# Window attention phase: key splitting scheduled closer to use, first quad split per key/value head, and the output staging clear moved into the tile loop

A Trainium2 kernel in raw Bass, reviewed for correctness before it was run.

## The reference

~~~python
import math
import jax, jax.numpy as jnp
from jax import lax
import numpy as np
D_MODEL = 1024
BATCH = 1
SEQ = 2048
DEPTH = 1
CHUNK = 64
N_META = 16
PREFIX_LEN = 128
HEAD_DIM = 64
A_HEADS = 8
A_KV_HEADS = 2
A_GROUP = A_HEADS // A_KV_HEADS
WINDOW = 128
WINDOW_CHUNKS = WINDOW // CHUNK
B_HEADS = 8
Q_BLOCK = 128
D_MIX = (A_HEADS + B_HEADS) * HEAD_DIM
N_BUCKETS = 32
MAX_DISTANCE = 128
N_GROUPS = 4
EXPERTS_PER_GROUP = 8
N_EXPERTS = N_GROUPS * EXPERTS_PER_GROUP
TOP_K_IN_GROUP = 2
D_EXPERT = 512
MOE_BLOCK = 128
LN_EPS = 1e-5
DN_ALPHA = (2 * DEPTH) ** 0.25
DN_BETA = (8 * DEPTH) ** -0.25
N_IN = 2 * A_HEADS * 0 + A_HEADS * HEAD_DIM + 2 * A_KV_HEADS * HEAD_DIM + 3 * B_HEADS * HEAD_DIM + B_HEADS
kernel_name = "hybrid_swa_sink_fox_hmoe_block"
def layer_norm(x, g, b):
    xf = x.astype(jnp.float32)
    mu = jnp.mean(xf, -1, keepdims=True)
    var = jnp.mean(jnp.square(xf - mu), -1, keepdims=True)
    y = (xf - mu) * lax.rsqrt(var + LN_EPS)
    return (y * g.astype(jnp.float32) + b.astype(jnp.float32)).astype(x.dtype)
def t5_bucket(rel):
    half = N_BUCKETS // 2
    max_exact = half // 2
    n = jnp.abs(rel)
    nf = jnp.maximum(n, 1).astype(jnp.float32)
    large = max_exact + (jnp.log(nf / max_exact) / math.log(MAX_DISTANCE / max_exact)
                         * (half - max_exact)).astype(jnp.int32)
    large = jnp.minimum(large, half - 1)
    return jnp.where(rel > 0, half, 0) + jnp.where(n < max_exact, n, large)
def chunk_band(t):
    lead, ncp = t.shape[0], t.shape[1]
    meta = jnp.broadcast_to(t[:, :1, :N_META], (lead, ncp, N_META) + t.shape[3:])
    segs = [meta]
    for j in range(WINDOW_CHUNKS - 1, 0, -1):
        segs.append(jnp.concatenate([jnp.zeros_like(t[:, :j]), t[:, :-j]], axis=1))
    segs.append(t)
    return jnp.concatenate(segs, axis=2)
def to_padded(t):
    filler = jnp.zeros((t.shape[0], PREFIX_LEN - N_META) + t.shape[2:], t.dtype)
    return jnp.concatenate([t[:, :N_META], filler, t[:, N_META:]], axis=1)
def from_padded(t):
    return jnp.concatenate([t[:, :N_META], t[:, PREFIX_LEN:]], axis=1)
def sliding_sink_attention(q, k, v, sinks, rel_bias, pos, key_real):
    b, lp, _ = q.shape
    ncp = lp // CHUNK
    qc = q.reshape(b, ncp, CHUNK, A_KV_HEADS, A_GROUP, HEAD_DIM)
    kb = chunk_band(k.reshape(b, ncp, CHUNK, A_KV_HEADS, HEAD_DIM))
    vb = chunk_band(v.reshape(b, ncp, CHUNK, A_KV_HEADS, HEAD_DIM))
    kbl = kb.shape[2]
    s = jnp.einsum('bcqhgd,bckhd->bchgqk', qc, kb).astype(jnp.float32) * (HEAD_DIM ** -0.5)
    qpos = pos.reshape(ncp, CHUNK)
    kpos = chunk_band(qpos[None])[0]
    bucket = t5_bucket(kpos[:, None, :] - qpos[:, :, None])
    bias = rel_bias.astype(jnp.float32)[bucket]
    bias = bias.reshape(ncp, CHUNK, kbl, A_KV_HEADS, A_GROUP).transpose(0, 3, 4, 1, 2)
    kmask = chunk_band(key_real.reshape(1, ncp, CHUNK))[0].at[:, :N_META].set(True)
    s = jnp.where(kmask[None, :, None, None, None, :], s + bias[None], -jnp.inf)
    sink = jnp.broadcast_to(sinks.astype(jnp.float32).reshape(1, 1, A_KV_HEADS, A_GROUP, 1, 1),
                            s.shape[:-1] + (1,))
    p = jax.nn.softmax(jnp.concatenate([s, sink], axis=-1), axis=-1)[..., :-1]
    o = jnp.einsum('bchgqk,bckhd->bcqhgd', p.astype(v.dtype), vb)
    return o.reshape(b, lp, A_HEADS * HEAD_DIM)
def forgetting_attention(q, k, v, log_f, key_valid):
    b, lp, _ = q.shape
    q = q.reshape(b, lp, B_HEADS, HEAD_DIM)
    k = k.reshape(b, lp, B_HEADS, HEAD_DIM)
    v = v.reshape(b, lp, B_HEADS, HEAD_DIM)
    cum = jnp.swapaxes(jnp.cumsum(log_f, axis=1), 1, 2)
    idx = jnp.arange(lp)
    outs = []
    for i in range(lp // Q_BLOCK):
        lo, hi = i * Q_BLOCK, (i + 1) * Q_BLOCK
        s = jnp.einsum('bqhd,bkhd->bhqk', q[:, lo:hi], k[:, :hi]).astype(jnp.float32) * (HEAD_DIM ** -0.5)
        s = s + cum[:, :, lo:hi, None] - cum[:, :, None, :hi]
        mask = (idx[None, :hi] <= idx[lo:hi, None]) & key_valid[None, :hi]
        p = jax.nn.softmax(jnp.where(mask, s, -jnp.inf), axis=-1)
        outs.append(jnp.einsum('bhqk,bkhd->bqhd', p.astype(v.dtype), v[:, :hi]))
    return jnp.concatenate(outs, axis=1).reshape(b, lp, B_HEADS * HEAD_DIM)
def hierarchical_moe(h, w_rg, b_rg, w_re, b_re, w_e_gate, w_e_up, w_e_down):
    b, l, d = h.shape
    xt = h.reshape(-1, d)
    m = xt.shape[0]
    xf = xt.astype(jnp.float32)
    g_logits = xf @ w_rg.astype(jnp.float32) + b_rg.astype(jnp.float32)
    g_prob = jax.nn.softmax(g_logits, axis=-1)
    g_idx = jnp.argmax(g_logits, axis=-1)
    g_w = jnp.take_along_axis(g_prob, g_idx[:, None], axis=1)
    e_logits = (xf @ w_re.astype(jnp.float32) + b_re.astype(jnp.float32)).reshape(m, N_GROUPS, EXPERTS_PER_GROUP)
    e_sel = jnp.take_along_axis(e_logits, g_idx[:, None, None], axis=1)[:, 0]
    top_v, top_i = lax.top_k(e_sel, TOP_K_IN_GROUP)
    gate = jax.nn.softmax(top_v, axis=-1) * g_w
    expert = g_idx[:, None].astype(jnp.int32) * EXPERTS_PER_GROUP + top_i.astype(jnp.int32)
    n_assign = m * TOP_K_IN_GROUP
    flat_e = expert.reshape(-1)
    flat_tok = jnp.repeat(jnp.arange(m, dtype=jnp.int32), TOP_K_IN_GROUP)
    flat_g = gate.reshape(-1).astype(h.dtype)
    order = jnp.argsort(flat_e)
    se = flat_e[order]
    counts = jnp.bincount(flat_e, length=N_EXPERTS)
    padded = (counts + MOE_BLOCK - 1) // MOE_BLOCK * MOE_BLOCK
    start = jnp.cumsum(counts) - counts
    pend = jnp.cumsum(padded)
    pstart = pend - padded
    dest = pstart[se] + jnp.arange(n_assign, dtype=jnp.int32) - start[se]
    nb = (n_assign + N_EXPERTS * (MOE_BLOCK - 1) + MOE_BLOCK - 1) // MOE_BLOCK
    prows = nb * MOE_BLOCK
    row_tok = jnp.zeros((prows,), jnp.int32).at[dest].set(flat_tok[order])
    row_g = jnp.zeros((prows,), h.dtype).at[dest].set(flat_g[order])
    blk_e = jnp.minimum(jnp.searchsorted(pend, jnp.arange(nb, dtype=jnp.int32) * MOE_BLOCK, side='right'),
                        N_EXPERTS - 1)
    xs = xt[row_tok].reshape(nb, MOE_BLOCK, d)
    def expert_block(args):
        xb, e = args
        hid = jax.nn.silu(xb @ w_e_gate[e]) * (xb @ w_e_up[e])
        return hid @ w_e_down[e]
    ys = lax.map(expert_block, (xs, blk_e))
    y = jnp.zeros_like(xt).at[row_tok].add(ys.reshape(prows, d) * row_g[:, None])
    return y.reshape(b, l, d)
def setup_inputs(seed: int = 0) -> dict:
    key = jax.random.key(seed)
    ks = jax.random.split(key, 24)
    f32 = jnp.float32
    def nrm(k, shape, scale):
        return jax.random.normal(k, shape, f32) * scale
    return {
        'x': nrm(ks[0], (BATCH, SEQ, D_MODEL), 1.0),
        'meta': nrm(ks[1], (N_META, D_MODEL), 1.0),
        'ln_in_g': 1.0 + nrm(ks[2], (D_MODEL,), 0.02),
        'ln_in_b': nrm(ks[3], (D_MODEL,), 0.02),
        'rel_bias': nrm(ks[4], (N_BUCKETS, A_HEADS), 0.5),
        'w_in': nrm(ks[5], (DEPTH, D_MODEL, N_IN), D_MODEL ** -0.5),
        'b_f': jnp.linspace(1.0, 6.0, B_HEADS, dtype=f32)[None, :] + nrm(ks[6], (DEPTH, B_HEADS), 0.1),
        'sinks': nrm(ks[7], (DEPTH, A_HEADS), 0.5),
        'w_o': nrm(ks[8], (DEPTH, D_MIX, D_MODEL), D_MIX ** -0.5 * DN_BETA),
        'ln1_g': 1.0 + nrm(ks[9], (DEPTH, D_MODEL), 0.02),
        'ln1_b': nrm(ks[10], (DEPTH, D_MODEL), 0.02),
        'w_rg': nrm(ks[11], (DEPTH, D_MODEL, N_GROUPS), D_MODEL ** -0.5),
        'b_rg': nrm(ks[12], (DEPTH, N_GROUPS), 0.01),
        'w_re': nrm(ks[13], (DEPTH, D_MODEL, N_EXPERTS), D_MODEL ** -0.5),
        'b_re': nrm(ks[14], (DEPTH, N_EXPERTS), 0.01),
        'w_e_gate': nrm(ks[15], (DEPTH, N_EXPERTS, D_MODEL, D_EXPERT), D_MODEL ** -0.5),
        'w_e_up': nrm(ks[16], (DEPTH, N_EXPERTS, D_MODEL, D_EXPERT), D_MODEL ** -0.5),
        'w_e_down': nrm(ks[17], (DEPTH, N_EXPERTS, D_EXPERT, D_MODEL), D_EXPERT ** -0.5 * DN_BETA),
        'ln2_g': 1.0 + nrm(ks[18], (DEPTH, D_MODEL), 0.02),
        'ln2_b': nrm(ks[19], (DEPTH, D_MODEL), 0.02),
    }
def reference(x, meta, ln_in_g, ln_in_b, rel_bias, w_in, b_f, sinks, w_o, ln1_g, ln1_b,
              w_rg, b_rg, w_re, b_re, w_e_gate, w_e_up, w_e_down, ln2_g, ln2_b):
    b, s, d = x.shape
    h = jnp.concatenate([jnp.broadcast_to(meta.astype(x.dtype)[None], (b, N_META, d)), x], axis=1)
    h = layer_norm(h, ln_in_g, ln_in_b)
    lp = PREFIX_LEN + s
    idx = jnp.arange(lp, dtype=jnp.int32)
    is_meta = idx < N_META
    is_real = idx >= PREFIX_LEN
    key_valid = is_meta | is_real
    pos = jnp.where(is_real, idx - (PREFIX_LEN - N_META), jnp.where(is_meta, idx, 0))
    sizes = [A_HEADS * HEAD_DIM, A_KV_HEADS * HEAD_DIM, A_KV_HEADS * HEAD_DIM,
             B_HEADS * HEAD_DIM, B_HEADS * HEAD_DIM, B_HEADS * HEAD_DIM, B_HEADS]
    splits = [int(c) for c in np.cumsum(sizes)[:-1]]
    for l in range(DEPTH):
        proj = h @ w_in[l]
        qa, ka, va, qb, kb, vb, fb = jnp.split(proj, splits, axis=-1)
        log_f = jax.nn.log_sigmoid(fb.astype(jnp.float32) + b_f[l].astype(jnp.float32))
        o_a = sliding_sink_attention(to_padded(qa), to_padded(ka), to_padded(va),
                                     sinks[l], rel_bias, pos, is_real)
        o_b = forgetting_attention(to_padded(qb), to_padded(kb), to_padded(vb),
                                   to_padded(log_f), key_valid)
        mix = from_padded(jnp.concatenate([o_a, o_b], axis=-1)) @ w_o[l]
        h = layer_norm(DN_ALPHA * h + mix, ln1_g[l], ln1_b[l])
        ffn = hierarchical_moe(h, w_rg[l], b_rg[l], w_re[l], b_re[l],
                               w_e_gate[l], w_e_up[l], w_e_down[l])
        h = layer_norm(DN_ALPHA * h + ffn, ln2_g[l], ln2_b[l])
    return h[:, N_META:]
_drawn_inputs = setup_inputs
def setup_inputs(seed=0):
    import zlib
    import numpy as np
    out = dict(_drawn_inputs(seed))
    spreads = {}
    factors = {'meta': 8.022,
     'sinks': 64.0,
     'b_rg': 7.108,
     'b_re': 19.711,
     'ln2_g': 8.469,
     'ln2_b': 8.271}
    for name, (base, spread) in spreads.items():
        noise = np.random.default_rng([zlib.crc32(name.encode()), seed]).standard_normal(out[name].shape)
        drawn = base * np.exp(spread * noise) if base else spread * noise
        out[name] = __import__('jax').numpy.asarray(drawn.astype(out[name].dtype))
    for name, factor in factors.items():
        out[name] = (out[name] * factor).astype(out[name].dtype)
    return out
~~~

## The kernel before

This version passed the check below.

Parts that the change does not touch are left out, as marked.

~~~python
import math
from contextlib import ExitStack
import concourse.bass as bass
from concourse import mybir
ALU = mybir.AluOpType
ACT = mybir.ActivationFunctionType
AX = mybir.AxisListType
F32 = mybir.dt.float32
F32R = mybir.dt.float32r
I32 = mybir.dt.int32
U32 = mybir.dt.uint32
P = 128
D = 1024
KT = D // P
SEQ = 2048
META = 16
TOK = SEQ + META
TILES = SEQ // P
HD = 64
A_HEADS = 8
A_KV = 2
B_HEADS = 8
HEADS = A_HEADS + B_HEADS
CHUNK = 64
N_BUCKETS = 32
MAX_DISTANCE = 128
N_IN = (A_HEADS + 2 * A_KV + 3 * B_HEADS) * HD + B_HEADS
SCALE = HD ** -0.5
EPS = 1e-5
ALPHA = 2 ** 0.25
N_GROUPS = 4
PER_GROUP = 8
N_EXPERTS = N_GROUPS * PER_GROUP
D_EXPERT = 512
NEG = -1e30
SBT = 512
SBS = SEQ // SBT
CHUNKS = (N_IN - B_HEADS) // P
Q_CHUNKS = [0, 1, 2, 3, 6, 7, 8, 9]
K_CHUNKS = [4, 10, 11, 12, 13]
V_CHUNKS = [5, 14, 15, 16, 17]
QK_CHUNKS = sorted(Q_CHUNKS + K_CHUNKS)
GROUP_CHUNKS = 3
GROUPS = CHUNKS // GROUP_CHUNKS
BIAS_R0 = P + 2 * CHUNK - 65
BIAS_TAB = 320
RAW = TOK + SEQ + (TILES + 1) * HD
W_AHEAD = RAW // D
# ... lines 49 to 52 left out
class Space:
# ... lines 54 to 57 left out
    def sb(self, name, shape, dt=F32):
        return self.ctx.enter_context(self.nc.sbuf_tensor(f"{self.phase}_{name}", shape, dt))
    def ps(self, name, shape, dt=F32):
        return self.ctx.enter_context(self.nc.psum_tensor(f"{self.phase}_{name}", shape, dt))
    def sem(self, name):
        self.cleared.append(self.nc.alloc_semaphore(name=f"{self.phase}_{name}"))
# ... lines 64 to 68 left out
    def pool_dma_sem(self, name):
        return self.sems.enter_context(self.nc.semaphore(f"{self.phase}_{name}"))
def row_broadcast(ap, parts):
    return bass.AP(ap.tensor, ap.offset, [[0, parts]] + [list(x) for x in ap.ap])
WINDOW_PAD = CHUNK - META
WINDOW_SPAN = META + CHUNK + P
WINDOW_QUAD = 4
WINDOW_FIRST = WINDOW_PAD + WINDOW_QUAD * P + META
WINDOW_QUERIES = 3
WINDOW_VALUES = 4
WIDE = (A_KV * WINDOW_FIRST + WINDOW_QUERIES * A_HEADS * P + 2 * WINDOW_VALUES * A_KV * (HD + 1)
# ... lines 80 to 126 left out
def phase_project(nc, sems, ident, t, gates, ahead):
    with ExitStack() as ctx:
        m = Space(nc, ctx, "proj", sems)
        V_COLS = (1 + 4) * P
        VW = V_COLS + B_HEADS
        V_HALF = VW // 2
        GW = 2 * P
        SLOTS = 6
# ... lines 135 to 195 left out
        META_N = 4
        W_PIECES = 4
        QK = len(QK_CHUNKS)
        CHUNK_GROUPS = [(0, 1), (2, 3), (4,), (6, 7), (8, 9), (10, 11), (12, 13)]
        GROUPS = len(CHUNK_GROUPS)
        GATE_AT = 1
        NORM_AT = {0: 0, 3: 1, 7: 2, 10: 3}
        TURN_AT = {3: 0, 6: 1}
# ... lines 204 to 246 left out
        def _(sp):
            def load_x(n):
                src = t["meta"] if n == META_N else t["x"][0, (n - (n > META_N)) * P:(n - (n > META_N) + 1) * P, :]
                rows = META if n == META_N else P
                wait(sp, normed, n - 1)
                sp.dma_start(xt[0:rows, n % 2], src).then_inc(x_in[n % 2], 16)
            def load_wv(piece):
                wait(sp, w_split, piece - 1)
                ks = slice(2 * piece, 2 * piece + 2)
                dst = w_raw[:, piece % 2, 0:2 * VW].rearrange("p (k n) -> p k n", n=VW)
                src = t["w_in"][0].rearrange("(k p) n -> p k n", p=P)[:, ks]
                sp.dma_start(dst[:, :, 0:P], src[:, :, V_CHUNKS[0] * P:(V_CHUNKS[0] + 1) * P]).then_inc(w_in[piece % 2], 16)
                sp.dma_start(dst[:, :, P:VW], src[:, :, V_CHUNKS[1] * P:N_IN]).then_inc(w_in[piece % 2], 16)
            def load_w(G):
                chunks = CHUNK_GROUPS[G % GROUPS]
# ... lines 262 to 284 left out
            for sb in range(SBS):
                for i in range(QK):
                    if sb + 1 < SBS and i in NORM_AT:
                        load_x(tile_n(4 * (sb + 1) + NORM_AT[i]))
                    if starts_group(i):
                        G = group_of(sb, i) + 2
# ... lines 291 to 293 left out
            for i in range(2):
                sp.wait_ge(h_stored[i], 16 * sum(1 for n in range(TILES + 1) if n % 2 == i and n != META_N))
            sp.wait_ge(table_stored, 16)
            load_biases(sp, t, ahead)
            for i in range(3):
                sp.wait_ge(qk_stored[i], 16 * sum(1 for k in range(QK) if qk_slot(0, k) == i))
            sp.wait_ge(meta_stored, 16 * len(K_CHUNKS))
            load_window_keys(sp, t, window_tiles(ahead)["k_first"], ahead["win_k_in"][0])
# ... lines 302 to 310 left out
        def _(pool):
# ... lines 312 to 321 left out
            def store_v(vi):
                T = v_order[vi]
# ... lines 324 to 327 left out
            def store_chunk(sb, i):
# ... lines 329 to 334 left out
                if sb % 2 == 0:
                    pool.dma_start(dst[row:row + P, first:first + SBT], qk_out[:, slot]).then_inc(qk_stored[slot], 16)
                else:
                    for half in range(2):
# ... lines 339 to 362 left out
            for i in range(2):
                pool.wait_ge(h_stored[i], 16 * sum(1 for n in range(TILES + 1) if n % 2 == i and n != META_N))
                pool.wait_ge(v_stored[i], 16 * len(v_order[i::2]))
            for i in range(3):
                pool.wait_ge(qk_stored[i], 16 * sum(1 + s % 2 for s in range(SBS) for k in range(QK) if qk_slot(s, k) == i))
            pool.wait_ge(meta_stored, 16 * len(K_CHUNKS))
            pool.wait_ge(table_stored, 16)
        @block.scalar
        def _(act):
# ... lines 372 to 436 left out
            for sb in range(SBS):
# ... lines 438 to 440 left out
                for i in range(QK):
# ... lines 442 to 455 left out
                    if ends_group(i):
                        G = group_of(sb, i) + 2
# ... lines 458 to 462 left out
        def _(dve):
# ... lines 464 to 477 left out
            def turn_low(T):
                dve.wait_ge(hT_high, tile_n(T) + 1)
                at = hT_slot(T) * P
                nc.vector.tensor_tensor(hT_lo[:, :, at:at + P], ps_hT[:], hT_hi[:, :, at:at + P].bitcast(F32),
                                        ALU.subtract).then_inc(hT_split, 1)
            def wv_low(piece):
                dve.wait_ge(w_high, piece + 1)
                ks = slice(2 * piece, 2 * piece + 2)
                nc.vector.tensor_tensor(wv_lo[:, ks], w_raw[:, piece % 2, 0:2 * VW].rearrange("p (k n) -> p k n", n=VW),
                                        wv_hi[:, ks].bitcast(F32), ALU.subtract).then_inc(w_split, 1)
            def weights_low(G):
                width = len(CHUNK_GROUPS[G % GROUPS]) * P
                dve.wait_ge(w_high, W_PIECES + G + 1)
                nc.vector.tensor_tensor(w_lo[:, G % 2, :, 0:width],
                                        w_raw[:, G % 2].rearrange("p (k n) -> p k n", n=GW)[:, :, 0:width],
                                        w_hi[:, G % 2, :, 0:width].bitcast(F32), ALU.subtract).then_inc(w_split, 1)
            def v_copy(vi):
                T = v_order[vi]
# ... lines 496 to 524 left out
            nc.vector.tensor_tensor(mT[:, :, META:2 * META], ps_hT[:, :, 0:META], mT[:, :, 0:META].bitcast(F32),
                                    ALU.subtract).then_inc(hT_split, 1)
            weights_low(1)
            v_copy(3)
# ... lines 529 to 534 left out
            for sb in range(SBS):
# ... lines 536 to 541 left out
                for i in range(QK):
                    if sb + 1 < SBS and i in NORM_AT:
                        norm(tile_n(4 * (sb + 1) + NORM_AT[i]))
                    if ends_group(i):
                        G = group_of(sb, i) + 2
# ... lines 547 to 556 left out
            for i in range(2):
                dve.wait_ge(h_stored[i], 16 * sum(1 for n in range(TILES + 1) if n % 2 == i and n != META_N))
            nc.vector.memset(win["k_first"][:, :, 0:WINDOW_PAD], 0.0)
            nc.vector.memset(win["v_cur"][:, :, :, HD:HD + 1], 1.0)
# ... lines 561 to 573 left out
        def _(pe):
# ... lines 575 to 582 left out
            def value_products(vi, turn_after=None, turned=None):
                T = v_order[vi]
# ... lines 585 to 694 left out
def phase_window(nc, sems, ident, t, gates, ahead):
    with ExitStack() as ctx:
        m = Space(nc, ctx, "win", sems)
        PREV = META + CHUNK
        SPAN = PREV + P
        PAD = WINDOW_PAD
        QUAD = WINDOW_QUAD
        S_BANKS, T_BANKS = 3, 3
# ... lines 703 to 746 left out
        inverse = m.sem("inverse")
        oT_out = m.sem("oT_out")
        o_turned = m.sem("o_turned")
        o_ready = m.sem("o_ready")
        o_stored = [m.pool_dma_sem(f"o_stored{i}") for i in range(2)]
        block = ctx.enter_context(nc.Block())
        LAST = TILES + 3
        def rounds(body):
            for n in range(LAST):
                body(n)
        def is_tile(n):
            return 0 <= n < TILES
        def windows(kv, quad, tensor):
            tiles = slice(QUAD * quad, QUAD * (quad + 1))
            keys = k_first if quad == 0 else k_raw[:]
            raw = keys[:, kv]
            return ((bass.AP(raw.tensor, raw.offset + QUAD * quad * P,
                             [list(raw.ap[0]), [P, QUAD], [1, SPAN - META]]), tensor[:, kv, tiles, META:SPAN]),
                    (keys[:, kv, PAD:PAD + META].unsqueeze(1).to_broadcast([P, QUAD, META]), tensor[:, kv, tiles, 0:META]))
        @block.sync
        def _(sp):
            load_window_keys(sp, t, k_raw, k_in[1])
            for n in range(3, TILES):
                sp.wait_ge(q_split, n - 2)
                load_window_queries(sp, t, ahead, n)
                if n >= WINDOW_VALUES:
                    sp.wait_ge(pv_used, 2 * (n - 3))
                    load_window_values(sp, t, ahead, n)
            sp.wait_ge(fox_zeroed, 1)
            load_head(sp, t, ahead, 0)
        @block.gpsimd
        def _(pool):
            nc.gpsimd.memset(raw_head(ahead)[2][:, TILES], 0.0).then_inc(fox_zeroed, 1)
            def keys_low(quad):
                pool.wait_ge(k_high, 4 * (quad + 1))
                pool.wait_ge(q_split, quad + 1)
                for kv in range(A_KV):
                    for i, ((src, dst), (_, high)) in enumerate(zip(windows(kv, quad, k_lo), windows(kv, quad, k_hi))):
                        pool.wait_ge(k_split, 4 * quad + 2 * kv + i)
                        nc.gpsimd.tensor_tensor(dst, src, high.bitcast(F32), ALU.subtract).then_inc(k_split, 1)
            def queries_low(n):
                pool.wait_ge(q_high, n + 1)
                pool.wait_ge(q_split, n)
                pool.wait_ge(k_split, 4 * min(n, TILES // QUAD))
                nc.gpsimd.tensor_tensor(q_two[HD:P, n % 3], q_raw[HD:P, n % WINDOW_QUERIES], q_two[HD:P, n % 3].bitcast(F32),
                                        ALU.subtract).then_inc(q_split, 1)
            def store(n):
                if n == 8:
                    pool.wait_ge(dstep, 4)
                    pool.dma_start(t["ncum"], fa[:]).then_inc(cum_stored, 16)
                if n in (TILES // 2, TILES - 1):
                    nc.gpsimd.drain()
                pool.wait_ge(o_ready, 2 * (n + 1))
                pool.dma_start(t["o"][n * P:(n + 1) * P, 0:A_HEADS * HD], o[:, n % 2]).then_inc(o_stored[n % 2], 16)
            def body(n):
                if n > 0 and is_tile(n + 1):
                    queries_low(n + 1)
                if n < TILES // QUAD - 1:
                    keys_low(n + 1)
                if is_tile(n - 3):
                    store(n - 3)
            rounds(body)
            pool.wait_ge(cum_stored, 16)
            for i in range(2):
                pool.wait_ge(o_stored[i], 16 * TILES // 2)
        @block.scalar
        def _(act):
            def keys_high(quad):
                act.wait_ge(k_in[min(quad, 1)], 16 * 2 * A_KV)
                for kv in range(A_KV):
                    for src, dst in windows(kv, quad, k_hi):
                        nc.scalar.activation(dst, src, ACT.Copy).then_inc(k_high, 1)
            def queries_high(n):
                act.wait_ge(q_in[n % WINDOW_QUERIES], 32 * (n // WINDOW_QUERIES + 1))
                wait(act, s_done, 4 * (n - 2))
                nc.scalar.activation(q_two[:, n % 3], q_raw[:, n % WINDOW_QUERIES], ACT.Copy).then_inc(q_high, 1)
            def exponentials(n, half):
                act.wait_ge(maxed, n + 1)
                for h in range(4 * half, 4 * half + 4):
                    nc.scalar.activation(s[:, n % 3, h], s[:, n % 3, h], ACT.Exp, bias=ntop[:, n % 3, h:h + 1]
                                         ).then_inc(probs, 1)
            def sink_exponentials(n):
                act.wait_ge(gapped, n + 1)
                wait(act, summed, 2 * (n - 2))
                nc.scalar.activation(esink[:, n % 3], gap[:, n % 3], ACT.Exp).then_inc(sink_exp, 1)
            def copy_turned(n, kv):
                act.wait_ge(p_turned, 4 * n + 2 * kv + 2)
                wait(act, pv_used, 2 * (n - 2) + kv + 1)
                nc.scalar.activation(pT[:, n % 2, 2 * kv + 1], ps_pT[(4 * n + 2 * kv + 1) % T_BANKS][:], ACT.Copy
                                     ).then_inc(pT_act, 1)
            def copy_outputs(n, kv):
                act.wait_ge(pv_used, 2 * n + kv + 1)
                wait(act, o_turned, 2 * (n - 1) + kv + 1)
                nc.scalar.activation(oT[0:HD + 1, kv], ps_o[kv][0:HD + 1], ACT.Copy).then_inc(oT_out, 1)
            act.wait_ge(zeroed, 1)
            queries_high(0)
            keys_high(0)
            queries_high(1)
            def body(n):
                if n < TILES // QUAD - 1:
                    keys_high(n + 1)
                if n == 3:
                    act.wait_ge(dstep, 1)
                    nc.scalar.activation(fa[:], forget[:], ACT.Abs).then_inc(fstep, 1)
                if n == 4:
                    act.wait_ge(fstep, 1)
                    nc.scalar.activation(fa[:], fa[:], ACT.Exp, scale=-1.0).then_inc(fstep, 1)
                if n == 5:
                    act.wait_ge(fstep, 2)
                    nc.scalar.activation(fa[:], fa[:], ACT.Ln, bias=one[:]).then_inc(fstep, 1)
                for half in range(2):
                    if is_tile(n - 1):
                        exponentials(n - 1, half)
                    if half == 0 and is_tile(n - 3):
                        copy_outputs(n - 3, 1)
                    if is_tile(n - 2):
                        copy_turned(n - 2, half)
                if is_tile(n - 1):
                    sink_exponentials(n - 1)
                if is_tile(n + 2):
                    queries_high(n + 2)
                if is_tile(n - 2):
                    copy_outputs(n - 2, 0)
            rounds(body)
        @block.vector
        def _(dve):
            nc.vector.memset(oT[:], 0.0).then_inc(zeroed, 1)
            def keys_low(quad):
                dve.wait_ge(k_high, 4 * (quad + 1))
                for kv in range(A_KV):
                    for (src, dst), (_, high) in zip(windows(kv, quad, k_lo), windows(kv, quad, k_hi)):
                        nc.vector.tensor_tensor(dst, src, high.bitcast(F32), ALU.subtract).then_inc(k_split, 1)
            def queries_low(n):
                dve.wait_ge(q_high, n + 1)
                nc.vector.tensor_tensor(q_two[HD:P, n % 3], q_raw[HD:P, n % WINDOW_QUERIES], q_two[HD:P, n % 3].bitcast(F32),
                                        ALU.subtract).then_inc(q_split, 1)
            def add_bias(n, pair):
                add = bias0 if n == 0 else bias
                if pair == 0:
                    wait(dve, p_turned, 4 * (n - 2))
                dve.wait_ge(s_done, 4 * n + pair + 1)
                for j in range(2):
                    h = 2 * pair + j
                    nc.vector.tensor_tensor_reduce(out=s[:, n % 3, h], in0=ps_s[(4 * n + pair) % S_BANKS][:, j, 0:SPAN],
                                                   in1=add[:, h], scale=1.0, scalar=sink[:, h:h + 1], op0=ALU.add,
                                                   op1=ALU.max, accum_out=top[:, n % 3, h:h + 1]).then_inc(biased, 1)
            def maxima(n):
# ... lines 894 to 896 left out
                wait(dve, sink_exp, n - 2)
                nc.vector.tensor_tensor(gap[:, n % 3], sink[:], top[:, n % 3], ALU.subtract).then_inc(gapped, 1)
            def copy_turned(n, kv):
                dve.wait_ge(p_turned, 4 * n + 2 * kv + 1)
# ... lines 901 to 906 left out
                    dve.wait_ge(sink_exp, n + 1)
                    wait(dve, o_stored[n % 2], 16 * (n // 2))
                dve.wait_ge(o_turned, 2 * n + kv + 1)
                total = ps_o[kv][:].rearrange("p (h d) -> p h d", d=P)[:, :, HD:HD + 1].squeeze(2)
                nc.vector.tensor_tensor(inv[:, n % 3, heads], total, esink[:, n % 3, heads], ALU.add).then_inc(summed, 1)
                dve.wait_ge(summed, 2 * n + kv + 1)
                nc.vector.reciprocal(inv[:, n % 3, heads], inv[:, n % 3, heads]).then_inc(inverse, 1)
                dve.wait_ge(inverse, 2 * n + kv + 1)
                nc.vector.tensor_tensor(o[:, n % 2].rearrange("p (h d) -> p h d", d=HD)[:, heads],
                                        ps_o[kv][:].rearrange("p (h d) -> p h d", d=P)[:, :, 0:HD],
                                        inv[:, n % 3, heads].unsqueeze(2).to_broadcast([P, 4, HD]),
                                        ALU.mult).then_inc(o_ready, 1)
            queries_low(0)
            keys_low(0)
            def body(n):
                if is_tile(n):
                    add_bias(n, 0)
                if n == 0:
                    queries_low(1)
                if is_tile(n):
                    add_bias(n, 1)
                if is_tile(n - 3):
                    divide(n - 3, 0)
                if is_tile(n):
                    add_bias(n, 2)
                if is_tile(n - 2):
                    copy_turned(n - 2, 0)
                if is_tile(n):
                    add_bias(n, 3)
                    maxima(n)
                if is_tile(n - 3):
                    divide(n - 3, 1)
# ... lines 939 to 942 left out
                if n == 3:
                    dve.wait_ge(dstep, 1)
                    dve.wait_ge(fstep, 1)
                    nc.vector.tensor_scalar(forget[:], forget[:], 0.0, None, ALU.min).then_inc(dstep, 1)
                if n == 6:
                    dve.wait_ge(fstep, 3)
                    dve.wait_ge(dstep, 2)
                    nc.vector.tensor_tensor(forget[:], fa[:], forget[:], ALU.subtract).then_inc(dstep, 1)
                if n == 7:
                    dve.wait_ge(dstep, 3)
                    nc.vector.tensor_tensor_scan(fa[:], one[:].to_broadcast([B_HEADS, TOK]), forget[:], 0.0,
                                                 ALU.mult, ALU.add).then_inc(dstep, 1)
            rounds(body)
        @block.tensor
        def _(pe):
            def scores(n, pair):
                if pair == 0:
                    pe.wait_ge(q_split, n + 1)
                    if n % QUAD == 0:
                        pe.wait_ge(k_split, 4 * (n // QUAD + 1))
                wait(pe, biased, 2 * (4 * n + pair - S_BANKS + 1))
                for j in range(2):
                    h = 2 * pair + j
                    kv = h // (A_HEADS // A_KV)
                    out = ps_s[(4 * n + pair) % S_BANKS][:, j, 0:SPAN]
                    nc.tensor.matmul(out, q_two[:, n % 3, h], k_hi[:, kv, n], start=True, stop=False)
                    done = nc.tensor.matmul(out, q_two[:, n % 3, h], k_lo[:, kv, n], start=False, stop=True)
                done.then_inc(s_done, 1)
            def turn(n, i):
                place = 4 * n + i
                out = ps_pT[place % T_BANKS]
                if i % 2 == 0:
# ... lines 975 to 988 left out
                wait(pe, o_ready, 2 * (n - 1) + kv + 1)
                pe.wait_ge(pT_dve, 2 * n + kv + 1)
                pe.wait_ge(pT_act, 2 * n + kv + 1)
                out = ps_o[kv][0:HD + 1]
                nc.tensor.matmul(out, v_prev[0:PREV, slot, kv], pT[0:PREV, turned, 2 * kv], start=True, stop=False)
                nc.tensor.matmul(out, v_cur[:, slot, kv], pT[:, turned, 2 * kv + 1], start=False, stop=True
                                 ).then_inc(pv_used, 1)
            def turn_back(n, kv):
                pe.wait_ge(oT_out, 2 * n + kv + 1)
                for j in range(4):
                    done = nc.tensor.transpose(ps_o[kv][:, j * P:(j + 1) * P], oT[:, kv, j * P:(j + 1) * P], ident[:])
                done.then_inc(o_turned, 1)
            pe.wait_ge(zeroed, 1)
            def body(n):
                if is_tile(n):
                    scores(n, 0)
                if is_tile(n - 3):
                    values(n - 3, 1)
                if is_tile(n):
                    scores(n, 1)
                    scores(n, 2)
                if is_tile(n - 3):
                    turn_back(n - 3, 0)
                if is_tile(n - 2):
                    turn(n - 2, 0)
                    turn(n - 2, 1)
                if is_tile(n):
# ... lines 1016 to 1035 left out
def phase_forget(nc, sems, ident, t, ahead):
    with ExitStack() as ctx:
        m = Space(nc, ctx, "fox", sems)
        GROUPS4 = TILES // 4
        UNITS = B_HEADS * GROUPS4
        BLOCKS = TILES + 1
        MASK = -2.0 ** 100
        R_BANKS, T_BANKS = 3, 4
        P_SLOTS = 6
        LAG = 4
        PIECES = 4
        FIRST = SBT + META
# ... lines 1048 to 1111 left out
        K_COLS = [slice(0, FIRST)] + [slice(SBT * i + META, SBT * (i + 1) + META) for i in range(1, PIECES)]
        Q_COLS = [slice(SBT * i, SBT * (i + 1)) for i in range(PIECES)]
        V_ROWS = [slice(0, 8), slice(8, BLOCKS)]
        SPLITS = [("v", 0), ("k", 0), ("q", 0), ("v", 1)] + [(what, i) for i in range(1, PIECES) for what in "kq"]
        def steps():
            SPREAD = 0.7
# ... lines 1118 to 1151 left out
        def _(sp):
# ... lines 1153 to 1166 left out
            for h in range(1, B_HEADS):
                sp.wait_ge(v_split, 2 * h)
                load_values(h)
                sp.wait_ge(k_split, PIECES * h)
                load_keys(h, slice(0, FIRST), 0)
                load_keys(h, slice(FIRST, TOK), 1)
                sp.wait_ge(q_split, PIECES * h)
                load_queries(h, slice(0, SBT), 0)
                load_queries(h, slice(SBT, SEQ), 1)
                if h >= 2:
                    sp.wait_ge(biased, rows_before[GROUPS4 * (h - 1)])
                sp.dma_start(ncum[:, h % 2], row_broadcast(t["ncum"][h], P)).then_inc(cum_in[h % 2], 16)
            sp.wait_ge(k_split, PIECES * B_HEADS)
            sp.wait_ge(q_split, PIECES * B_HEADS)
            sp.wait_ge(v_split, 2 * B_HEADS)
            for k in range(KT):
# ... lines 1183 to 1187 left out
        def _(pool):
# ... lines 1189 to 1193 left out
            def split_low(h, what, i):
                u = h % 2
                for sem, count in latest.items():
                    pool.wait_ge({"k": k_split, "q": q_split, "v": v_split}[sem], count)
                latest.clear()
                latest[what] = (2 if what == "v" else PIECES) * h + i + 1
                if what == "k":
                    pool.wait_ge(k_high, PIECES * h + i + 1)
                    pool.wait_ge(k_split, PIECES * h + i)
                    nc.gpsimd.tensor_tensor(k_lo[:, u, K_COLS[i]], k_raw[:, K_COLS[i]], k_hi[:, u, K_COLS[i]].bitcast(F32),
                                            ALU.subtract).then_inc(k_split, 1)
                elif what == "q":
                    pool.wait_ge(q_high, PIECES * h + i + 1)
                    pool.wait_ge(q_split, PIECES * h + i)
                    nc.gpsimd.tensor_tensor(q_two[HD:P, u, Q_COLS[i]], q_raw[HD:P, Q_COLS[i]],
                                            q_two[HD:P, u, Q_COLS[i]].bitcast(F32), ALU.subtract).then_inc(q_split, 1)
                else:
                    pool.wait_ge(v_high, 2 * h + i + 1)
                    pool.wait_ge(v_split, 2 * h + i)
                    nc.gpsimd.tensor_tensor(v_two[:, u, V_ROWS[i], HD:2 * HD], v_raw[:, V_ROWS[i]],
                                            v_two[:, u, V_ROWS[i], 0:HD].bitcast(F32), ALU.subtract).then_inc(v_split, 1)
            def store(n):
                h, g = units[n]
                pool.wait_ge(inverse, n + 1)
                pool.wait_ge(folded, n + 1)
                for sem, count in latest.items():
                    pool.wait_ge({"k": k_split, "q": q_split, "v": v_split}[sem], count)
                latest.clear()
                nc.gpsimd.tensor_tensor(o[:, n % 2], o[:, n % 2], inv[:, n % 2].unsqueeze(2).to_broadcast([P, 4, HD]),
# ... lines 1223 to 1236 left out
        def _(act):
            def split_high(h, what, i):
                u = h % 2
                if what == "k":
                    act.wait_ge(k_in[min(i, 1)], 32 * (h + 1))
                    if h >= 2:
                        act.wait_ge(rows_done, rows_before[GROUPS4 * (h - 1)])
                    nc.scalar.activation(k_hi[:, u, K_COLS[i]], k_raw[:, K_COLS[i]], ACT.Copy).then_inc(k_high, 1)
                elif what == "q":
                    act.wait_ge(q_in[min(i, 1)], 32 * (h + 1))
                    if h >= 2:
                        act.wait_ge(rows_done, rows_before[GROUPS4 * (h - 1)])
# ... lines 1249 to 1269 left out
            def copy_output(n):
                act.wait_ge(pv_done, blocks_before[n + 1])
                wait(act, o_turned, n - 1)
                nc.scalar.activation(oT[:, n % 2], ps_o[:], ACT.Copy).then_inc(oT_out, 1)
            act.wait_ge(future_ready, 2)
            nc.scalar.activation(future_r[:], future[:], ACT.Copy).then_inc(masks_ready, 1)
# ... lines 1276 to 1290 left out
        def _(dve):
            def split_low(h, what, i):
                u = h % 2
                if what == "k":
                    dve.wait_ge(k_high, PIECES * h + i + 1)
                    nc.vector.tensor_tensor(k_lo[:, u, K_COLS[i]], k_raw[:, K_COLS[i]], k_hi[:, u, K_COLS[i]].bitcast(F32),
                                            ALU.subtract).then_inc(k_split, 1)
                elif what == "q":
                    dve.wait_ge(q_high, PIECES * h + i + 1)
                    nc.vector.tensor_tensor(q_two[HD:P, u, Q_COLS[i]], q_raw[HD:P, Q_COLS[i]],
                                            q_two[HD:P, u, Q_COLS[i]].bitcast(F32), ALU.subtract).then_inc(q_split, 1)
                else:
                    dve.wait_ge(v_high, 2 * h + i + 1)
                    nc.vector.tensor_tensor(v_two[:, u, V_ROWS[i], HD:2 * HD], v_raw[:, V_ROWS[i]],
                                            v_two[:, u, V_ROWS[i], 0:HD].bitcast(F32), ALU.subtract).then_inc(v_split, 1)
            def maxima(r):
                n, j, c, key, width = rows[r]
# ... lines 1308 to 1320 left out
            def tops(which):
                n, j = which // 4, which % 4
                g = units[n][1]
                dve.wait_ge(biased, rows_before[n] + sum(len(row_chunks(4 * g + i)) for i in range(j + 1)))
                nc.vector.tensor_reduce(ntop[:, n % 2, j:j + 1], mx[g][:, j], AX.X, ALU.max, negate=True).then_inc(maxed, 1)
            def probabilities_low(k):
                n, b, keys, skip = blocks[k]
                dve.wait_ge(p_high, k + 1)
                nc.vector.tensor_tensor(p_lo[0:keys, k % P_SLOTS, skip:SBT], ps_t[k % T_BANKS][0:keys, skip:SBT],
                                        p_hi[0:keys, k % P_SLOTS, skip:SBT].bitcast(F32), ALU.subtract).then_inc(p_split, 1)
            def divide(n):
                g = units[n][1]
# ... lines 1333 to 1362 left out
        def _(pe):
# ... lines 1364 to 1369 left out
            def scores(r):
# ... lines 1371 to 1373 left out
                if j == 0 and c == 0:
                    pe.wait_ge(k_split, PIECES * h + g + 1)
                    pe.wait_ge(q_split, PIECES * h + g + 1)
                bank = score_bank(("row", r))
                out, queries, keys = bank[:, 0:width], slice(i * P, (i + 1) * P), slice(key, key + width)
# ... lines 1379 to 1385 left out
            def turn(k):
# ... lines 1387 to 1390 left out
                for j in range(skip // P, 4):
                    if b == TILES:
                        pe.wait_ge(probs, pieces_before[n] + sum(len(row_pieces(4 * g + i)) for i in range(j + 1)))
                    at = row_at[g][j] + (0 if b == TILES else META + b * P)
                    done = nc.tensor.transpose(out[0:keys, j * P:(j + 1) * P], s[g % 2][:, at:at + keys], ident[:])
# ... lines 1396 to 1429 left out
MIXED_EARLY = TILES - 3
# ... lines 1431 to 1435 left out
def choose_group(v, then, logits, left_g, route, s, lo, hi):
    G, E, K = N_GROUPS, PER_GROUP, hi - lo
# ... lines 1438 to 1449 left out
def choose_experts(v, then, logits, left_x, route, s, lo, hi):
    X, K = N_EXPERTS, hi - lo
# ... lines 1452 to 1464 left out
def phase_mix(nc, sems, ident, t, logits, route, ahead):
    with ExitStack() as ctx:
        m = Space(nc, ctx, "mix", sems)
        NR = N_GROUPS + N_EXPERTS
# ... lines 1469 to 1620 left out
        def _(dve):
            def turned_low(n, slot, use):
                dve.wait_ge(oT_high, n + 1)
                nc.vector.tensor_tensor(oT_lo[:, slot], ps_oT[:], oT_hi[:, slot].bitcast(F32), ALU.subtract).then_inc(oT_split, 1)
            def residual(n, slot, use):
                dve.wait_ge(h_in[slot], 16 * (use + 1))
# ... lines 1627 to 1647 left out
            for k in range(KT):
                if k == 2:
                    turned_low(0, 0, 0)
                dve.wait_ge(w_high, k + 1)
                nc.vector.tensor_tensor(w_lo[:, k], w_piece(ahead, k), w_hi[:, k].bitcast(F32), ALU.subtract).then_inc(w_split, 1)
            dve.wait_ge(norm_in, 32)
            dve.wait_ge(router_in, 64)
# ... lines 1655 to 1735 left out
ROWS = 64
DT = D_EXPERT // P
NOBODY = 4 * SEQ
LEAST_PAIRS = 2 * SEQ // P // 2
def phase_route(nc, sems, ident, t, logits, route, fetch):
    with ExitStack() as ctx:
        m = Space(nc, ctx, "route", sems)
        T, G, E, X = TILES, N_GROUPS, PER_GROUP, N_EXPERTS
# ... lines 1744 to 1779 left out
        WHAT = 2
# ... lines 1781 to 1800 left out
        def _(sp):
            sp.wait_ge(listed, 1)
            first = sp.value_load(route["expert"][0:1, 0:1], min_val=0, max_val=N_EXPERTS - 1)
            for part in range(4):
                ks = slice(part * KT // 4, (part + 1) * KT // 4)
                for j, name in enumerate(("w_e_gate", "w_e_up")):
                    src = t[name][0, bass.ds(first, 1)].squeeze(0).rearrange("(k p) n -> p k n", p=P)
                    sp.dma_start(fetch["w_raw"][:, ks, j], src[:, ks]).then_inc(fetch["gu_in"][part], 16)
            for half in range(2):
                ks = slice(half * DT // 2, (half + 1) * DT // 2)
                src = t["w_e_down"][0, bass.ds(first, 1)].squeeze(0).rearrange("(k p) n -> p k n", p=P)
                sp.dma_start(fetch["d_raw"][:, ks], src[:, ks]).then_inc(fetch["dn_in"][half], 16)
        @block.gpsimd
        def _(pool):
# ... lines 1815 to 1847 left out
        def _(dve):
# ... lines 1849 to 1861 left out
            v.tensor_tensor_scan(sofar[:].rearrange("p x t -> p (x t)"), same[:].rearrange("p x t -> p (x t)"),
                                 logits["x"][:].rearrange("p x t -> p (x t)"), 0.0, ALU.mult, ALU.add).then_inc(both_ready, 1)
            v.tensor_tensor(den[:], top[1][:], top[0][:], ALU.subtract).then_inc(to_exp, 1)
            v.tensor_tensor(gcand[:], gl[:], route["top_group"][:].unsqueeze(2).to_broadcast([P, T, G]),
                            ALU.subtract).then_inc(to_exp, 1)
            then(v.tensor_tensor(second[:], logits["x"][:].rearrange("p x t -> p t x"), route["first_pick"][:], ALU.subtract))
            dve.wait_ge(counted, 1)
# ... lines 1869 to 1940 left out
def phase_experts(nc, sems, ident, t, route, fetch):
    with ExitStack() as ctx:
# ... lines 1943 to 1992 left out
        EARLY = 6
# ... lines 1994 to 2011 left out
        def _(sp):
# ... lines 2013 to 2015 left out
            def fetch_gate_up(b):
                expert, fresh = look_up(b)
                for part in range(4):
                    ks = slice(part * KT // 4, (part + 1) * KT // 4)
                    wait(sp, gu_split, KT * (b - 1) + KT // 4 * (part + 1))
                    for j, name in enumerate(("w_e_gate", "w_e_up")):
                        src = t[name][0, bass.ds(expert, 1)].squeeze(0).rearrange("(k p) n -> p k n", p=P)
                        sp.dma_start(w_raw[:, ks, j], src[:, ks], cond=fresh).then_inc(gu_in[part], 16)
            def fetch_down(b):
                expert, fresh = look_up(b)
                wait(sp, dn_split, DT * b)
                for half in range(2):
                    ks = slice(half * DT // 2, (half + 1) * DT // 2)
                    src = t["w_e_down"][0, bass.ds(expert, 1)].squeeze(0).rearrange("(k p) n -> p k n", p=P)
                    sp.dma_start(d_raw[:, ks], src[:, ks], cond=fresh).then_inc(dn_in[half], 16)
            fetch_gate_up(1)
            def body(b, slot, use):
# ... lines 2033 to 2130 left out
        def _(dve):
# ... lines 2132 to 2141 left out
            def gu_lows(b, ks):
                for k in ks:
                    dve.wait_ge(gu_high, KT * b + k + 1)
                    nc.vector.tensor_tensor(w_lo[:, k], w_raw[:, k].rearrange("p j n -> p (j n)"),
                                            w_hi[:, k].bitcast(F32), ALU.subtract).then_inc(gu_split, 1)
            def dn_lows(b):
                for k in range(DT):
# ... lines 2149 to 2306 left out
def hybrid_block_kernel(nc, t):
    with ExitStack() as ctx:
        for name, shape in (("h", (SEQ, D)), ("qT", (HEADS * HD, SEQ)), ("kT", ((A_KV + B_HEADS) * HD, TOK)),
# ... lines 2310 to 2312 left out
            t[name] = nc.dram_tensor(name, shape, F32, kind="Internal").ap()
        ident = ctx.enter_context(nc.sbuf_tensor("ident", [P, P], F32))
# ... lines 2315 to 2358 left out
_INS = ['x', 'meta', 'ln_in_g', 'ln_in_b', 'rel_bias', 'w_in', 'b_f', 'sinks', 'w_o', 'ln1_g', 'ln1_b',
        'w_rg', 'b_rg', 'w_re', 'b_re', 'w_e_gate', 'w_e_up', 'w_e_down', 'ln2_g', 'ln2_b']
def kernel(**inputs):
# ... lines 2362 to 2367 left out
    for name in _INS:
        a = _np.ascontiguousarray(inputs[name])
        arrays[f"in_{name}_dram"] = a
        t[name] = nc.dram_tensor(f"in_{name}_dram", a.shape, _mybir.dt.from_np(a.dtype), kind="ExternalInput").ap()
    t["out"] = nc.dram_tensor("out_0_dram", (1, SEQ, D), F32, kind="ExternalOutput").ap()
# ... lines 2373 to 2376 left out
~~~

## The change

The change shortens the start of the window phase. The first quad's keys are rounded and subtracted one key/value head at a time, so the first score products need only half of them. Later quads are rounded on ScalarE in rounds 1, 5 and 9 and completed on GpSimd one round later, instead of all being done in the first rounds. The clear of `oT` moves from the head of VectorE's stream into round 1, and its waits move to just before `oT` is first written or read.

~~~diff
--- before.py
+++ after.py
@@ -755,8 +755,10 @@
             for n in range(LAST):
                 body(n)
         def is_tile(n):
             return 0 <= n < TILES
+        def keys_at(quad):
+            return QUAD * quad - 3
         def windows(kv, quad, tensor):
             tiles = slice(QUAD * quad, QUAD * (quad + 1))
             keys = k_first if quad == 0 else k_raw[:]
             raw = keys[:, kv]
@@ -778,17 +780,17 @@
         def _(pool):
             nc.gpsimd.memset(raw_head(ahead)[2][:, TILES], 0.0).then_inc(fox_zeroed, 1)
             def keys_low(quad):
                 pool.wait_ge(k_high, 4 * (quad + 1))
-                pool.wait_ge(q_split, quad + 1)
+                pool.wait_ge(q_split, keys_at(quad) + 3)
                 for kv in range(A_KV):
                     for i, ((src, dst), (_, high)) in enumerate(zip(windows(kv, quad, k_lo), windows(kv, quad, k_hi))):
                         pool.wait_ge(k_split, 4 * quad + 2 * kv + i)
                         nc.gpsimd.tensor_tensor(dst, src, high.bitcast(F32), ALU.subtract).then_inc(k_split, 1)
             def queries_low(n):
                 pool.wait_ge(q_high, n + 1)
                 pool.wait_ge(q_split, n)
-                pool.wait_ge(k_split, 4 * min(n, TILES // QUAD))
+                pool.wait_ge(k_split, 4 * sum(1 for quad in range(TILES // QUAD) if quad == 0 or keys_at(quad) + 2 < n))
                 nc.gpsimd.tensor_tensor(q_two[HD:P, n % 3], q_raw[HD:P, n % WINDOW_QUERIES], q_two[HD:P, n % 3].bitcast(F32),
                                         ALU.subtract).then_inc(q_split, 1)
             def store(n):
                 if n == 8:
@@ -800,21 +802,22 @@
                 pool.dma_start(t["o"][n * P:(n + 1) * P, 0:A_HEADS * HD], o[:, n % 2]).then_inc(o_stored[n % 2], 16)
             def body(n):
                 if n > 0 and is_tile(n + 1):
                     queries_low(n + 1)
-                if n < TILES // QUAD - 1:
-                    keys_low(n + 1)
+                for quad in range(1, TILES // QUAD):
+                    if n == keys_at(quad) + 1:
+                        keys_low(quad)
                 if is_tile(n - 3):
                     store(n - 3)
             rounds(body)
             pool.wait_ge(cum_stored, 16)
             for i in range(2):
                 pool.wait_ge(o_stored[i], 16 * TILES // 2)
         @block.scalar
         def _(act):
-            def keys_high(quad):
+            def keys_high(quad, kvs=range(A_KV)):
                 act.wait_ge(k_in[min(quad, 1)], 16 * 2 * A_KV)
-                for kv in range(A_KV):
+                for kv in kvs:
                     for src, dst in windows(kv, quad, k_hi):
                         nc.scalar.activation(dst, src, ACT.Copy).then_inc(k_high, 1)
             def queries_high(n):
                 act.wait_ge(q_in[n % WINDOW_QUERIES], 32 * (n // WINDOW_QUERIES + 1))
@@ -837,15 +840,15 @@
             def copy_outputs(n, kv):
                 act.wait_ge(pv_used, 2 * n + kv + 1)
                 wait(act, o_turned, 2 * (n - 1) + kv + 1)
                 nc.scalar.activation(oT[0:HD + 1, kv], ps_o[kv][0:HD + 1], ACT.Copy).then_inc(oT_out, 1)
-            act.wait_ge(zeroed, 1)
+            keys_high(0, (0,))
             queries_high(0)
-            keys_high(0)
+            keys_high(0, (1,))
             queries_high(1)
             def body(n):
-                if n < TILES // QUAD - 1:
-                    keys_high(n + 1)
+                if n == 2:
+                    act.wait_ge(zeroed, 1)
                 if n == 3:
                     act.wait_ge(dstep, 1)
                     nc.scalar.activation(fa[:], forget[:], ACT.Abs).then_inc(fstep, 1)
                 if n == 4:
@@ -864,19 +867,20 @@
                 if is_tile(n - 1):
                     sink_exponentials(n - 1)
                 if is_tile(n + 2):
                     queries_high(n + 2)
+                for quad in range(1, TILES // QUAD):
+                    if n == keys_at(quad):
+                        keys_high(quad)
                 if is_tile(n - 2):
                     copy_outputs(n - 2, 0)
             rounds(body)
         @block.vector
         def _(dve):
-            nc.vector.memset(oT[:], 0.0).then_inc(zeroed, 1)
-            def keys_low(quad):
-                dve.wait_ge(k_high, 4 * (quad + 1))
-                for kv in range(A_KV):
-                    for (src, dst), (_, high) in zip(windows(kv, quad, k_lo), windows(kv, quad, k_hi)):
-                        nc.vector.tensor_tensor(dst, src, high.bitcast(F32), ALU.subtract).then_inc(k_split, 1)
+            def keys_low(quad, kv):
+                dve.wait_ge(k_high, 4 * quad + 2 * (kv + 1))
+                for (src, dst), (_, high) in zip(windows(kv, quad, k_lo), windows(kv, quad, k_hi)):
+                    nc.vector.tensor_tensor(dst, src, high.bitcast(F32), ALU.subtract).then_inc(k_split, 1)
             def queries_low(n):
                 dve.wait_ge(q_high, n + 1)
                 nc.vector.tensor_tensor(q_two[HD:P, n % 3], q_raw[HD:P, n % WINDOW_QUERIES], q_two[HD:P, n % 3].bitcast(F32),
                                         ALU.subtract).then_inc(q_split, 1)
@@ -915,15 +919,18 @@
                 nc.vector.tensor_tensor(o[:, n % 2].rearrange("p (h d) -> p h d", d=HD)[:, heads],
                                         ps_o[kv][:].rearrange("p (h d) -> p h d", d=P)[:, :, 0:HD],
                                         inv[:, n % 3, heads].unsqueeze(2).to_broadcast([P, 4, HD]),
                                         ALU.mult).then_inc(o_ready, 1)
+            keys_low(0, 0)
             queries_low(0)
-            keys_low(0)
+            keys_low(0, 1)
             def body(n):
                 if is_tile(n):
                     add_bias(n, 0)
                 if n == 0:
                     queries_low(1)
+                if n == 1:
+                    nc.vector.memset(oT[:], 0.0).then_inc(zeroed, 1)
                 if is_tile(n):
                     add_bias(n, 1)
                 if is_tile(n - 3):
                     divide(n - 3, 0)
@@ -957,10 +964,10 @@
         def _(pe):
             def scores(n, pair):
                 if pair == 0:
                     pe.wait_ge(q_split, n + 1)
-                    if n % QUAD == 0:
-                        pe.wait_ge(k_split, 4 * (n // QUAD + 1))
+                if n % QUAD == 0 and pair % 2 == 0:
+                    pe.wait_ge(k_split, 4 * (n // QUAD) + pair + 2)
                 wait(pe, biased, 2 * (4 * n + pair - S_BANKS + 1))
                 for j in range(2):
                     h = 2 * pair + j
                     kv = h // (A_HEADS // A_KV)
@@ -997,10 +1004,11 @@
                 pe.wait_ge(oT_out, 2 * n + kv + 1)
                 for j in range(4):
                     done = nc.tensor.transpose(ps_o[kv][:, j * P:(j + 1) * P], oT[:, kv, j * P:(j + 1) * P], ident[:])
                 done.then_inc(o_turned, 1)
-            pe.wait_ge(zeroed, 1)
             def body(n):
+                if n == 3:
+                    pe.wait_ge(zeroed, 1)
                 if is_tile(n):
                     scores(n, 0)
                 if is_tile(n - 3):
                     values(n - 3, 1)
~~~

## The check

The check is the build for the chip, then a run in the instruction-level simulator with its race detector on. The run must end, and the outputs must be finite and agree with the reference within bounds. The ways it can end:

A. it passes
B. a data race: two accesses to the same memory (SBUF, PSUM or DRAM) that nothing orders, a PSUM bank conflict among them
C. a semaphore race: a wait that different increments can meet, or an increment or clear that is not ordered with a wait and can change what the wait sees
D. deadlock or hang: instructions wait on each other for ever, whether the build finds the cycle, the simulator stops, or the run times out
E. NaN or inf turns up in an output or on the way
F. wrong values: finite, but they differ from the reference by more than the check allows
G. a read of memory that was never written or still holds another tile's data, or an access out of bounds
H. the build refuses the kernel: no space, an operand or instruction that the hardware rules do not allow, or a check of the builder such as low-precision accumulation
I. the chip stops the program with an error

## The review, before the run

With `TILES` 16 and `QUAD` 4 there are four quads. `keys_at` gives 1, 5 and 9 for quads 1 to 3.

**`k_high`.** Only ScalarE increments it. The two calls for quad 0 bring it to 2 and then 4, and rounds 1, 5 and 9 bring it to 8, 12 and 16. VectorE waits for `4 * quad + 2 * (kv + 1)`, which is 2 and then 4. GpSimd waits for 8, 12 and 16. `windows` yields two pieces per head, so 2 covers both pieces of head 0.

**`k_split`, with two incrementing engines.** VectorE makes increments 1 to 4. GpSimd's first subtraction for quad 1 waits for 4, and each later one waits for its exact predecessor, so no other increment can meet a wait. TensorE waits for `4 * (n // QUAD) + pair + 2`:
- n=0: 2, 4
- n=4: 6, 8
- n=8: 10, 12
- n=12: 14, 16

Pairs 0 and 1 use heads 0 to 3, so `kv` is 0. Pairs 2 and 3 use `kv` 1. Each wait covers the half that is read, and covers `k_hi` through the splitter's own wait on `k_high`. Pairs 1 and 3 need no wait because the PE stream is in order.

**GpSimd bookkeeping, the place that deserves the least trust.** The Trainium skill's GPSIMD page says consecutive Pool instructions are not a barrier between cores, so these counts must be exact.
- In round `keys_at + 1`, `queries_low(keys_at + 2)` runs first and leaves `q_split` at `keys_at + 3`. `keys_low` waits for exactly that: 4, 8 and 12.
- `queries_low(n)` counts a quad when `keys_at(quad) + 2 < n`. For n=2 and 3 this gives 4; n=4 to 7 gives 8; n=8 to 11 gives 12; n≥12 gives 16.
- The keys of quad 1 are split after `queries_low(3)` and before `queries_low(4)`, which matches. A count one too high here would hang; there is none.

**`q_split`.** VectorE gives 1 and 2, and GpSimd starts at tile 2 after waiting for 2. SP's reload of `q_raw` still waits for `n - 2`. ScalarE's reuse of a `q_two` slot still waits on `s_done` for tile n-3.

**`oT`.** VectorE clears it in round 1. The first ScalarE write is `copy_outputs(0, 0)` at the end of round 2, after `act.wait_ge(zeroed, 1)`. The first PE read is `turn_back(0, 0)` in round 3, after `pe.wait_ge(zeroed, 1)`. Rows above `HD + 1` are therefore zero before any transpose reads them. The old early waits ordered nothing except this memset, since it was VectorE's first instruction.

**Deadlock.**
- The memset follows `add_bias(1, 0)`, which needs `s_done` 5. That score pair needs `q_split` 2 and `biased` 4, all earlier work. Nothing before the memset needs round 2 of ScalarE or round 3 of PE.
- PE round 4 needs GpSimd rounds 2 and 3, hence ScalarE rounds 1 and 2, which need `maxed` 2 and `s_done` 8.
- For quad 2, PE round 8 needs GpSimd round 6, behind `store(2)`, which needs VectorE's divides of round 5.
- For quad 3, PE round 12 needs GpSimd round 10, behind `store(6)` and VectorE round 9. All edges point backward.
- At the start, VectorE waits for `k_high` 2, `q_high` 1, `k_high` 4. ScalarE produces them in that order.

**Storage.** `k_hi` and `k_lo` are indexed by tile without a modulus, so late splitting overwrites nothing live. `k_raw` is loaded once, behind `k_in[1]`. `load_head` is issued after `q_split` 13, which GpSimd reaches only after `keys_low(3)`, so later reads of raw keys still precede it.

**Other points.** Before `add_bias(0, 0)` VectorE has met every ScalarE wait that it met before. Shapes, dtypes and partition starts are unchanged. The arithmetic is the same, so numerics do not move. No PSUM bank changes owner or order.

Chances: A 0.94, B 0.02, C 0.01, D 0.015, E 0.002, F 0.005, G 0.004, H 0.003, I 0.001.

Forecast: A

## The result

The version failed with a data race.

~~~text
RaceCondition: Serialization hazard (Pool instruction with Q7 core 4 writing SBUF partitions 64-79 then Pool instruction with Q7 core 0 writing SBUF partitions 64-79): the earlier instruction is Pool instruction #126 and engine Pool is only synchronized with Pool instructions through #125 when the current instruction issues; two Q7 cores both reading, or both writing, the same 16 SBUF partitions at the same time can corrupt data and hang the Pool engine (seen on trn2 hardware). Make the Pool engine wait for the earlier instruction's completion before it issues the current one.
Earlier instruction:
I-3819 :  PL Memset out=[dt.float32@ahead_raw_set+5136:[[5200, 128], [1, 64]]] mode=Const constant=0  update:S[win_fox_zeroed]++1
Current instruction:
I-3823 :  PL TensorTensor wait:S[win_k_split]>=4 out=[dt.float32r@win_q_two_set+198656:[[3072, 64], [1, 1024]]] in=[dt.float32@gates_wide_set+554112:[[8608, 64], [1, 1024]], dt.float32@win_q_two_set+198656:[[3072, 64], [1, 1024]]] op=AluOpType.subtract  update:S[win_q_split]++1
~~~

## The repair

A later version passed the same check. Against the failing version:

~~~diff
--- before.py
+++ after.py
@@ -773,18 +773,19 @@
                 load_window_queries(sp, t, ahead, n)
                 if n >= WINDOW_VALUES:
                     sp.wait_ge(pv_used, 2 * (n - 3))
                     load_window_values(sp, t, ahead, n)
             sp.wait_ge(fox_zeroed, 1)
             load_head(sp, t, ahead, 0)
         @block.gpsimd
         def _(pool):
             nc.gpsimd.memset(raw_head(ahead)[2][:, TILES], 0.0).then_inc(fox_zeroed, 1)
+            pool.wait_ge(fox_zeroed, 1)
             def keys_low(quad):
                 pool.wait_ge(k_high, 4 * (quad + 1))
                 pool.wait_ge(q_split, keys_at(quad) + 3)
                 for kv in range(A_KV):
                     for i, ((src, dst), (_, high)) in enumerate(zip(windows(kv, quad, k_lo), windows(kv, quad, k_hi))):
                         pool.wait_ge(k_split, 4 * quad + 2 * kv + i)
                         nc.gpsimd.tensor_tensor(dst, src, high.bitcast(F32), ALU.subtract).then_inc(k_split, 1)
             def queries_low(n):
                 pool.wait_ge(q_high, n + 1)
~~~

## Why

The fault is an unordered pair of Pool instructions: the memset that opens the Pool stream, and the first query subtraction after it. The memset is `nc.gpsimd.memset(raw_head(ahead)[2][:, TILES], 0.0).then_inc(fox_zeroed, 1)`. In the message its output has 128 partitions, starting at partition 0.

The later instruction is a `queries_low`. Its output offset 198656 is 64 × 3072 + 2048, which is partition 64 and slot 2 of `q_two` with 1024 elements per slot. Slot 2 with a wait of `S[win_k_split]>=4` means tile 2, because tile 5 would wait for 8. Tile 2 is handled in Pool round 1.

The two write different tensors but share partitions 64 to 127. For partitions 64-79 the message names core 4 in the memset and core 0 in the subtraction. The subtraction covers `q_two[HD:P, ...]`, so the checker counts cores from the instruction's start partition. Two different cores may then write the same 16 partitions at once.

In the new code nothing on Pool stands between the two:
- Round 0 is empty, since `keys_at(quad) + 1` is 2, 6 or 10 and `queries_low` needs `n > 0`.
- Round 1 starts with `queries_low(2)`, which waits for `q_high` 3, `q_split` 2 and `k_split` 4.
- `q_high` comes from ScalarE. `q_split` 1 and 2 come from VectorE's two `queries_low` calls, and `k_split` 1 to 4 from VectorE's `keys_low(0, 0)` and `keys_low(0, 1)`.

None of these counts contains a Pool completion. Pool is therefore synchronised only through instruction #125, and the memset is #126.

The version before had the same memset and no wait on `fox_zeroed` in the Pool stream, yet it passed. There, round 0 ran `keys_low(1)`. Its first subtraction covers all partitions from 0, as the whole-partition slices such as `tensor[:, kv, tiles, META:SPAN]` in `windows` show, so each core met only its own partitions. Its later pieces waited for `k_split` 5, 6 and 7. In round 1, `queries_low(2)` waited for `4 * min(2, 4)`, which is 8, and Pool itself had made increments 5 to 8. Those waits covered the memset as well.

The change moved `keys_low(1)` to round 2 and lowered that wait from 8 to 4. Together these removed the accidental ordering. Restoring the wait of 8 alone would block round 1, because the increments it needs would come from round 2 of the same stream.

The repair is the single added line `pool.wait_ge(fox_zeroed, 1)` after the memset. The memset's own completion is the only increment shown on that semaphore, so Pool issues nothing further until the memset has finished on every core. This cures the pair rather than hiding it. SP's own `sp.wait_ge(fox_zeroed, 1)` is unaffected. The repair changes no other line, so the new key schedule, the counts and the move of the `oT` clear all passed as they stood.

The evidence does not settle how often the two would overlap in time.

## On a chip

The tool message says that two Q7 cores writing the same 16 partitions at once can corrupt data and hang the Pool engine, and that this was seen on trn2 hardware, so the hazard is real if the two overlap. The subtraction first waits for ScalarE and VectorE work and the memset is only 64 elements per partition, so an actual overlap may be rare, but no order in the code excludes it. No chip run of this kernel is shown.

## The review in hindsight

The review called the Pool bookkeeping the least trusted place and cited the right rule, then checked it only among `queries_low` and `keys_low`. The count in "For n=2 and 3 this gives 4" is right, but the review tested it only against the schedule and did not connect it with who made those four increments. All four are VectorE's, as are the first two of `q_split`.

The assumption was that exact counts between the two subtraction loops order every Pool instruction. The memset, printed as the first line of the Pool block, was never placed in the list.

The code gave the hint. `queries_low` reads no keys, so its `k_split` wait is not for its own operands: from n=4 on it orders Pool against its own earlier key splits, and at n=2 and 3 it covers no Pool work. Asking what had to be finished before the first call in round 1 leads to `fox_zeroed`, on which Pool never waited. The skill's GPSIMD page gives each core fixed partitions, and under that mapping alone this pair would look harmless; the core numbering from the start partition appears only in the tool message.

## What to carry to other kernels

When instructions on GpSimd are moved or a wait between them is lowered, list its whole stream in order and, for each neighbouring pair whose start partitions differ, name the wait that the earlier one's own completion satisfies, or the explicit drain between them. A count met by another engine's increments orders nothing between two Pool instructions unless that engine had itself waited, directly or through others, for the earlier one's completion. Include set-up instructions such as memsets, even when they touch unrelated tensors, since for this hazard the checker compares partitions and cores rather than bytes.
